# A change to a kernel

A Trainium2 kernel in raw Bass. Each change is traced through the code before it is run; then its result is given, and at the end why.

## The inputs

From the reference program:

~~~python
D_MODEL = 1024
BATCH = 1
SEQ = 512
DEPTH = 1
GRID_W = 64
WIN_H_MAX = 8
WIN_W = 16
ATTN_HEADS = 8
ATTN_HEAD_DIM = 64
ATTN_WIDTH = ATTN_HEADS * ATTN_HEAD_DIM
DN_HEADS = 4
DN_HEAD_DIM = 128
DN_WIDTH = DN_HEADS * DN_HEAD_DIM
DN_CONV = 5
DN_CHUNK = 64
D_MIX = ATTN_WIDTH + DN_WIDTH
IN_COLS = 3 * ATTN_WIDTH + 4 * DN_WIDTH + 4 * DN_HEADS
N_GROUPS = 8
EXPERTS_PER_GROUP = 8
N_EXPERTS = N_GROUPS * EXPERTS_PER_GROUP
TOP_K_IN_GROUP = 2
D_EXPERT = D_MODEL // 4
MOE_BLOCK = 256
EPS = 1e-6
ML_HEADS = 4
ML_HEAD_DIM = 256
ML_W = ML_HEADS * ML_HEAD_DIM
ML_CHUNK = 64
SC_W = D_MODEL
CONV_K = 3
SB_HEADS = 16
SB_HEAD_DIM = 64
SB_W = SB_HEADS * SB_HEAD_DIM
SB_BLOCK = 128
N_BRANCH = 3
D_FF = 4 * D_MODEL
SPLIT_SIZES = (ML_W, ML_W, ML_W, ML_W, ML_HEADS, ML_HEADS,
               SC_W, SC_W, SC_W,
               SB_W, SB_W, SB_W,
               D_MODEL, D_MODEL, D_MODEL)
N_IN = sum(SPLIT_SIZES)
_drawn_inputs = setup_inputs
def setup_inputs(seed=0):
    out = dict(first_inputs(seed))
    for name, value in second_inputs(seed + 1).items():
        if name != "x":
            out[name + "_2"] = value
    return out
def setup_inputs(seed=0):
    import zlib
    import numpy as np
    out = dict(_drawn_inputs(seed))
    spreads = {}
    factors = {'ln1_g': 2.751,
     'attn_q_norm_g': 3.846,
     'attn_k_norm_g': 4.367,
     'attn_out_norm_g': 11.996,
     'dn_out_norm_g': 5.118,
     'ln2_g': 3.954,
     'router_group_b': 6.877,
     'router_expert_b': 4.398,
     'ml_norm_g_2': 149.328,
     'norm_mlp_g_2': 10.296,
     'norm_final_g_2': 23.435,
     'conv_w_2': 2.881,
     'w_sc_proj_2': 2.892,
     'w_sb_proj_2': 4.328}
    for name, (base, spread) in spreads.items():
        noise = np.random.default_rng([zlib.crc32(name.encode()), seed]).standard_normal(out[name].shape)
        drawn = base * np.exp(spread * noise) if base else spread * noise
        out[name] = __import__('jax').numpy.asarray(drawn.astype(out[name].dtype))
    for name, factor in factors.items():
        out[name] = (out[name] * factor).astype(out[name].dtype)
    return out
~~~

## The kernel

This version passes the check below. Parts that the changes do not touch are left out, as marked.

~~~python
from contextlib import contextmanager
import numpy as np
import concourse.bass as bass
from concourse import mybir
F32 = mybir.dt.float32
F32R = mybir.dt.float32r
I32 = mybir.dt.int32
U32 = mybir.dt.uint32
ALU = mybir.AluOpType
ACT = mybir.ActivationFunctionType
X_AXIS = mybir.AxisListType.X
P = 128
T = 512
TT = T // P
D = 1024
KT = D // P
EPS = 1e-6
HA, DA = 8, 64
GW, GH = 64, T // 64
WIN = 16
KROWS = 2 * GH - 2
HD, DD = 4, 128
CONV = 5
NG, EG = 8, 8
NE = NG * EG
DE = 256
SLOTS = 2 * T
BLK = 64
HM, DM = 4, 256
HS, DS = 16, 64
DFF = 4 * D
UNIT = 2048
UC = UNIT // KT
RAW = 4
SPLIT = 2
BIG = 1e30
COLS = {}
_n = 0
for _name, _w in (("ln1", KT), ("qg", 1), ("kg", 1), ("attn_out", 4), ("dn_out", 1), ("ln2", KT), ("ln2_i", KT),
                  ("mix2", KT), ("ml", KT), ("mlp2", KT), ("conv", 12 * CONV), ("conv2", KT * 3)):
    COLS[_name] = _n
    _n += _w
NCOLS = _n
ROWS = {}
_n = 0
for _name, _w in (("a_log", 8), ("dt_bias", 8), ("rb", NG + NE), ("b_if", 8)):
    ROWS[_name] = _n
# ... lines 48 to 53 stand in the diff
         "ones": p >= 0 * f}
    return np.stack([m[k].astype(np.float32) for k in CONSTS], axis=1)
def build(nc, x_in, cols_in, rows_in, consts_in, bias_in, w_in, w_ab, w_out, w_router, w_gate, w_up, w_down,
          w_in2, w_gates2, w_ml, w_sc, w_sb, w_out2, w_up2, w_down2, gfin_in, out, upto=None, blk=BLK):
    stages = []
    BANK = 24
    holders = {}
    for i in range(3 * BANK):
        h = nc.alloc_semaphore(f"local{i}")
# ... lines 63 to 66 left out
    def local(name):
        k = len(stages)
        i = used.get(k, 0)
        used[k] = i + 1
        num = banks[k % 3][i]
        if num in holders:
            nc.release_semaphore(holders[num])
        holders[num] = nc.alloc_semaphore(name, num=num)
        return holders[num]
    def sem(name):
        return nc.alloc_semaphore(name)
# ... lines 78 to 86 left out
    o_w = o_p + 4608
    end = 229344
    KB = 1024
    def at(name, offset, shape, dt=F32):
        size = int(np.prod(shape[1:])) * 4
        assert offset % 32 == 0 and offset + size <= end, (name, offset, size, end)
        return nc.alloc_sbuf_tensor_at(name, shape, dt, offset=offset)
# ... lines 94 to 100 left out
    cols = at("cols", o_cols, [P, NCOLS])
    rows = at("rows", o_rows, [P, NROWS])
    assert o_rows + 4 * NROWS <= o_w
    act_hi = at("act_hi", o_a, [P, KT, T], F32R)
    act_lo = at("act_lo", o_a + 16 * KB, [P, KT, T], F32R)
    PS = nc.alloc_psum_tensor("PS", [P, 8, 512], F32)
    const = {n: consts[:, i, :] for i, n in enumerate(CONSTS)}
    ident, ones = const["ident"], const["ones"]
    def col(name, j=0):
        return cols[:, COLS[name] + j:COLS[name] + j + 1]
    def row(name, n):
# ... lines 112 to 114 left out
    raw_full = [sem(f"raw_full{i}") for i in range(RAW)]
    hi_ready, lo_ready = sem("hi_ready"), sem("lo_ready")
    pe_unit = sem("pe_unit")
    evac = {n: sem(f"{n}_evac") for n in ("act", "dve")}
    done = {n: sem(f"{n}_stage") for n in ("pe", "act", "dve", "pool")}
    steps = {n: sem(f"{n}_steps") for n in ("act", "dve", "pool")}
    passed = {n: sem(f"{n}_passed") for n in ("sp", "pe", "pool")}
    def pass_wait(eng, name):
        eng.sem_inc(passed[name], 1)
    s_load = sem("s_load")
    s_small = sem("s_small")
    small_uses = []
    s_out = sem("s_out")
    class Steps:
        def __init__(self, eng, name):
            self.eng, self.sem, self.n = eng, steps[name], 0
        def __call__(self, ins):
            ins.then_inc(self.sem, 1)
            self.n += 1
            return self.n
        def wait(self, n=None):
            self.eng.wait_ge(self.sem, self.n if n is None else n)
# ... lines 137 to 139 left out
    class Stream:
        n = 0
        left = {"act": 0, "dve": 0}
    def raw_slot(u):
        return u % RAW
    def load_unit(sp, u, u_reg, view, src):
# ... lines 146 to 151 left out
        dst = raw[:, raw_slot(u), :]
        if view:
            dst = dst.rearrange(view[0], **view[1])
        sp.dma_start(dst, src).then_inc(raw_full[raw_slot(u)], 16)
# ... lines 156 to 163 left out
    def split_hi(act, u, u_reg, uses, wide=False):
# ... lines 165 to 173 left out
        nc.scalar.activation(parts(u, wide)[0], raw[:, raw_slot(u), :], ACT.Copy).then_inc(hi_ready, 1)
# ... lines 175 to 182 left out
    def add_stage(**parts):
        if group:
            group[-1].append(parts)
        else:
            stages.append(parts)
# ... lines 188 to 196 left out
    def dense(tag, sources, mode, out_fn, by, acc_hi=act_hi, acc_lo=act_lo, loaded=0, lent=None, act_also=None, dve_also=None, pool_part=None):
# ... lines 198 to 263 left out
        def pe_part(pe):
# ... lines 265 to 267 left out
        def taker(eng, st, j):
            if half_of[j] is None:
                eng.wait_ge(pe_unit, u0 + j + 1)
                out_fn(eng, st, j, psum_of(j)).then_inc(evac[bys[j]], 1)
            elif half_of[j] == 1:
                eng.wait_ge(s_mid, mids[j])
                out_fn(eng, st, j, psum_of(j, 0), slice(0, 2)).then_inc(evac[bys[j]], 1)
                eng.wait_ge(pe_unit, u0 + j + 1)
                out_fn(eng, st, j, psum_of(j, 1), slice(2, 4)).then_inc(evac[bys[j]], 1)
# ... lines 277 to 284 left out
        def dve_part(dve, st):
            for j in range(n):
                u = u0 + j
                if bys[j] == "dve":
                    taker(dve, st, j)
                split_lo(dve, u + 2, u + 2)
                if dve_also:
                    dve_also(dve, st, j, counts[j])
        add_stage(sp=sp_part, pe=pe_part, act=act_part, dve=dve_part, **({"pool": pool_part} if pool_part else {}))
    def halves(w, c0, n):
# ... lines 295 to 301 stand in the diff
                for tt in range(TT):
                    last = nc.tensor.transpose(PS[:, bank + c % 8, tt * P:(tt + 1) * P], src_tile(tt, c), ident)
                last.then_inc(s_t, 1)
        s_h = local(f"{tag}_h")
        def act_part(act, st):
            for c in range(n_c):
# ... lines 308 to 314 stand in the diff
            for c in range(n_c):
                dve.wait_ge(s_h, c + 1)
                g = gain(c) if gain else 1.0
                nc.vector.scalar_tensor_tensor(dst_lo[:, c, :], PS[:, bank + c % 8, :], g, dst_hi[:, c, :].bitcast(F32),
                                               ALU.mult, ALU.subtract)
        add_stage(pe=pe_part, act=act_part, dve=dve_part)
    def normalise(tag, src, dst, ss, inv, width, scratch, eps_scale=None, extra=1.0):
        groups = src.shape[1]
        eps_scale = width if eps_scale is None else eps_scale
        s_sq, s_var, s_std = local(f"{tag}_sq"), local(f"{tag}_var"), local(f"{tag}_std")
        few = groups == TT and width == D
        chunks = 4
        gc = groups // chunks
        sc = scratch.rearrange("p (g w) -> p g w", w=width)
        def act_part(act, st):
            for i in range(chunks):
                if few:
                    if i < 2:
                        nc.scalar.activation(sc[:, i, :], src[:, i, :], ACT.Square, accum_out=ss[:, i:i + 1]).then_inc(s_sq, 1)
                else:
                    nc.scalar.activation(sc[:, i * gc:(i + 1) * gc, :], src[:, i * gc:(i + 1) * gc, :], ACT.Square).then_inc(s_sq, 1)
            act.wait_ge(s_var, 1)
            nc.scalar.activation(inv, ss, ACT.Sqrt).then_inc(s_std, 1)
        def dve_part(dve, st):
# ... lines 339 to 343 left out
            else:
                for i in range(chunks):
# ... lines 346 to 348 left out
            nc.vector.tensor_scalar(ss, ss, 1.0 / eps_scale, EPS, ALU.mult, ALU.add).then_inc(s_var, 1)
            dve.wait_ge(s_std, 1)
            st.then(nc.vector.reciprocal(inv, inv))
            if extra != 1.0:
                st.then(nc.vector.tensor_scalar(inv, inv, extra, None, ALU.mult))
            if few:
                for i in range(groups):
                    nc.vector.tensor_scalar(dst[:, i, :], src[:, i, :], inv[:, i:i + 1], None, ALU.mult)
            else:
# ... lines 358 to 364 stand in the diff
    stat_b = at("stat_b", o_w + 128, [P, 32])
    def first_sp(sp):
        for tt in range(TT):
            sp.dma_start(x[:, tt, :], xv[:, tt, :]).then_inc(s_load, 16)
        sp.dma_start(consts[:, :, :], consts_in).then_inc(s_load, 16)
        sp.dma_start(cols[:, :], cols_in).then_inc(s_load, 16)
        sp.dma_start(rows[:, :], rows_in).then_inc(s_load, 16)
    s_bias = sem("s_bias")
# ... lines 373 to 379 stand in the diff
            split_hi(act, u, u, 1)
    def first_dve(dve, st):
        dve.wait_ge(s_load, 7 * 16)
        for u in range(SPLIT):
            split_lo(dve, u, u)
    add_stage(sp=first_sp, act=first_act, dve=first_dve, pe=lambda pe: pe.wait_ge(s_load, 7 * 16), pool=first_pool)
    normalise("n1", x[:, :, :], xn[:, :, :], stat_a[:, 0:TT], stat_b[:, 0:TT], D, sq_b[:, :])
    transposes("t1", lambda tt, c: xn[:, tt, c * P:(c + 1) * P], lambda c: col("ln1", c))
    q_tok = at("q_tok", o_b, [P, TT, 512])
    k_tok = at("k_tok", o_b + 8 * KB, [P, TT, 512])
    v_tok = at("v_tok", o_b + 16 * KB, [P, TT, 512])
    qT = at("qT", o_b + 24 * KB, [P, 4, T])
    kT = at("kT", o_w, [P, 4, T])
    mix = at("mix", o_m, [P, KT, T])
    sq_a = at("sq_a", o_m, [P, 2, TT * 512])
    stat_q = at("stat_q", o_w + 36 * KB, [P, 4, 32])
# ... lines 396 to 410 stand in the diff
        prob = at("prob", o_b + 8 * KB, [P, DEEP, 512])
        probT = at("probT", o_m, [P, DEEP, TT, P])
        o_tok = at("o_tok", o_b, [P, TT, 512])
        mx = at("mx", o_w + 40 * KB, [P, 32])
# ... lines 415 to 455 stand in the diff
            values(N - 2)
            values(N - 1)
        def act_part(act, st):
            def copy(u):
# ... lines 460 to 471 stand in the diff
                exponentials(u + 1)
                if u:
                    copy(u - 2)
                    copy(u - 1)
            copy(N - 2)
            copy(N - 1)
        def dve_part(dve, st):
            def head_out(h):
                dve.wait_ge(s_exp, TT * (h + 1))
                st.then(nc.vector.reciprocal(rinv[:, TT * h:TT * (h + 1)], rsum[:, TT * h:TT * (h + 1)]))
                dve.wait_ge(s_av, TT * (h + 1))
                nc.vector.tensor_tensor(o_tok[:, :, h * DA:(h + 1) * DA],
                                        PS[:, 6 + h % 2, 0:TT * DA].rearrange("p (t e) -> p t e", e=DA),
                                        rinv[:, TT * h:TT * (h + 1)].rearrange("p (t e) -> p t e", e=1).broadcast_to([P, TT, DA]),
                                        ALU.mult).then_inc(s_o, 1)
            dve.wait_ge(s_bias, 16)
            for u in range(N):
                h, i = divmod(u, TT)
# ... lines 490 to 505 stand in the diff
    sq_o = at("sq_o", o_b + 16 * KB, [P, TT * 512])
    ab_w = at("ab_w", o_b + 25 * KB, [P, KT, 16])
    def load_small(tag, w_dram, w_f32):
        small_uses.append(tag)
        add_stage(pool=lambda pool, st: pool.dma_start(w_f32[:, :, :], w_dram).then_inc(s_small, 16))
# ... lines 511 to 517 stand in the diff
    ab_wl = at("ab_wl", o_b + 26 * KB, [P, KT, 16], F32R)
    o_s = o_w + 36 * KB
    ab = at("ab", o_s, [P, TT, 16])
    def small_product(tag, w_f32, w_hi, w_lo, w_rows, n, dst):
        landed = (small_uses.index(tag) + 1) * 16
        s_wh, s_wl, s_p, s_r = local(f"{tag}_wh"), local(f"{tag}_wl"), local(f"{tag}_p"), local(f"{tag}_r")
        def act_part(act, st):
            act.wait_ge(s_small, landed)
            nc.scalar.activation(w_hi[:, :, :], w_f32[:, :, :], ACT.Copy).then_inc(s_wh, 1)
        def dve_part(dve, st):
# ... lines 528 to 532 left out
            nc.vector.tensor_copy(dst, PS[:, 6, 0:TT * n].rearrange("p (t n) -> p t n", n=n))
        def pe_part(pe):
# ... lines 535 to 543 left out
        add_stage(act=act_part, dve=dve_part, pe=pe_part)
    ab_rows = at("ab_rows", o_b + 27 * KB, [P, T])
    small_product("ab", ab_w, ab_wh, ab_wl, ab_rows, 16, ab[:, :, :])
    def dn_out_fn(eng, st, j, ps, ms=None):
# ... lines 548 to 566 left out
    def conv_stage():
        s_pads, s_c, s_g0, s_g1 = local("pads"), local("cv_c"), local("cv_g0"), local("cv_g1")
        def pool_part(pool, st):
            nc.gpsimd.memset(conv_in[:, :, 0:2], 0.0)
            nc.gpsimd.memset(conv_in[:, :, T + 2:T + 4], 0.0).then_inc(s_pads, 1)
        def convolve(dve, st, j):
            tiles = (2 * j, 2 * j + 1)
            for i in tiles:
                st(nc.vector.tensor_scalar(conv_o[:, i, :], conv_in[:, i, 0:T], col("conv", i * CONV), None, ALU.mult))
            for w in range(1, CONV):
                for i in tiles:
                    st.wait(st.n - 1 if w < CONV - 1 or i == tiles[0] else st.n)
                    last = nc.vector.scalar_tensor_tensor(conv_o[:, i, :], conv_in[:, i, w:w + T], col("conv", i * CONV + w),
                                                          conv_o[:, i, :], ALU.mult, ALU.add)
# ... lines 581 to 584 left out
        def dve_also(dve, st, j, left):
# ... lines 586 to 590 left out
            elif j <= 6:
                dve.wait_ge(evac["act"], left - 1)
# ... lines 593 to 598 left out
        def act_also(act, st, j, left):
            if j == 0:
                act.wait_ge(s_g0, 2)
                nc.scalar.activation(rates[:, :], row("a_log", 8), ACT.Exp).then_inc(s_g1, 1)
                nc.scalar.activation(t_c[:, :, :], t_b[:, :, :], ACT.Exp, scale=-1.0).then_inc(s_g1, 1)
                nc.scalar.activation(b_log[:, :, :], b_abs[:, :, :], ACT.Exp, scale=-1.0).then_inc(s_g1, 1)
                act.wait_ge(s_g1, 3)
                nc.scalar.activation(t_c[:, :, :], t_c[:, :, :], ACT.Ln, bias=1.0).then_inc(s_g1, 1)
                nc.scalar.activation(b_log[:, :, :], b_log[:, :, :], ACT.Ln, bias=1.0).then_inc(s_g1, 1)
# ... lines 608 to 618 left out
    def to_tokens():
        s_t, s_c = local("dt_t"), local("dt_c")
        def pe_part(pe):
# ... lines 622 to 629 left out
        def act_part(act, st):
            for u in range(3 * TT):
                act.wait_ge(s_t, u + 1)
                dst = (dq_tok, dk_tok, dv_tok)[u // TT]
                nc.scalar.activation(dst[:, u % TT, :], PS[:, u % 8, :], ACT.Copy).then_inc(s_c, 1)
        def pool_part(pool, st):
            for i, (n, m) in enumerate((("gt", -FAR), ("lt", -FAR), ("le", FAR), ("ge", FAR))):
                nc.gpsimd.tensor_scalar(far[:, i, :], const[n], m, -m, ALU.mult, ALU.add)
            nc.gpsimd.tensor_scalar(off16[:, :], const["diag16"], -1.0, 1.0, ALU.mult, ALU.add)
        add_stage(pe=pe_part, act=act_part, pool=pool_part)
# ... lines 640 to 659 left out
    def grams():
        s_g, s_gk = local("gr_g"), local("gr_gk")
        def pe_part(pe):
            for b, (rhs) in enumerate((dkT, dqT)):
                for h in range(HD):
                    for tt in range(TT):
# ... lines 666 to 668 left out
                        bank = (4 * b + h) % 6
# ... lines 670 to 679 left out
        def dve_part(dve, st):
# ... lines 681 to 688 left out
        add_stage(pe=pe_part, act=act_part, dve=dve_part)
# ... lines 690 to 707 left out
    def beta_exp():
        s_e = local("be_e")
        def act_part(act, st):
            nc.scalar.activation(t_a[:, :, :], gc[:, :, :], ACT.Exp).then_inc(s_e, 1)
        def dve_part(dve, st):
            dve.wait_ge(s_e, 1)
            nc.vector.tensor_tensor(bexp[:, :, :], t_a[:, :, :], beta[:, :, :], ALU.mult)
        add_stage(act=act_part, dve=dve_part)
    beta_exp()
    def delta():
# ... lines 718 to 811 left out
        def pe_part(pe):
# ... lines 813 to 829 left out
        def take(eng, who, a, s, hb):
# ... lines 831 to 835 left out
            for dst, how, b in mine:
                ps = PS[:, 3 * hb + b, :]
                out = flat(dst, hb)
                if who == "act":
                    nc.scalar.activation(out, ps, ACT.Copy).then_inc(s_ea, 1)
# ... lines 841 to 844 left out
                else:
                    nc.vector.scalar_tensor_tensor(dst[:, hb, :, :], ps.rearrange("p (a b) -> p a b", b=P), -1.0,
                                                   middle(ident, TT), ALU.mult, ALU.add).then_inc(s_ev, 1)
# ... lines 848 to 854 left out
        def act_decay(act, a, hb):
            act.wait_ge(s_dr, 2 * a.b + hb + 1)
            for tt in range(TT):
                last = nc.scalar.activation(a.lo_m[:, hb, tt, :], a.lo_m[:, hb, tt, :], ACT.Exp, scale=-1.0,
                                            bias=lnb[:, tt, a.dh[hb]:a.dh[hb] + 1])
            last.then_inc(s_de, 1)
        def act_query(act, a, hb):
            act.wait_ge(s_qr, 2 * a.b + hb + 1)
            nc.scalar.activation(flat(a.qkT, hb), flat(a.qkT, hb), ACT.Exp)
            nc.scalar.activation(flat(a.qeT, hb), PS[:, 6 + hb, :], ACT.Exp).then_inc(s_qe, 1)
        def act_last(act, a):
# ... lines 866 to 868 left out
            nc.scalar.activation(kdsc[:, e, :], kdsc[:, e, :], ACT.Exp).then_inc(s_kx, 1)
# ... lines 870 to 935 left out
        def dve_state(dve, a, n):
# ... lines 937 to 939 left out
            for hb in range(2):
# ... lines 941 to 947 left out
                dst = dn_o[:, tt, h * DD:(h + 1) * DD]
                if a.d == 0:
                    nc.vector.tensor_copy(dst, PS[:, 6 + hb, P:2 * P]).then_inc(s_oo, 1)
                else:
                    nc.vector.tensor_tensor(dst, dst, PS[:, 6 + hb, P:2 * P], ALU.add).then_inc(s_oo, 1)
        def dve_part(dve, st):
# ... lines 954 to 983 left out
        def pool_part(pool, st):
            for a in batches:
                for hb, h in enumerate(a.heads):
                    pool.wait_ge(s_qe, 2 * a.b + hb + 1)
                    nc.gpsimd.tensor_tensor(flat(a.qeT, hb), flat(a.qeT, hb), dqT[:, h, :], ALU.mult)
                    nc.gpsimd.tensor_tensor(flat(a.qkT, hb), flat(a.qkT, hb), KQ[:, h, :], ALU.mult).then_inc(s_qq, 1)
        add_stage(pool=pool_part, pe=pe_part, act=act_part, dve=dve_part)
# ... lines 991 to 996 left out
    def gate_z():
# ... lines 998 to 1000 left out
        def dve_part(dve, st):
            dve.wait_ge(s_z, 1)
            nc.vector.tensor_tensor(dn_n[:, :, :], dn_n[:, :, :], dn_z[:, :, :], ALU.mult)
        add_stage(act=act_part, dve=dve_part)
# ... lines 1005 to 1007 left out
    def split_into(tag, src, hi, lo):
        s_h = local(f"{tag}_h")
        def act_part(act, st):
            for c in range(0, KT, 2):
                nc.scalar.activation(hi[:, c:c + 2, :], src[:, c:c + 2, :], ACT.Copy).then_inc(s_h, 1)
        def dve_part(dve, st):
            for c in range(0, KT, 2):
                dve.wait_ge(s_h, c // 2 + 1)
                nc.vector.tensor_tensor(lo[:, c:c + 2, :], src[:, c:c + 2, :], hi[:, c:c + 2, :].bitcast(F32), ALU.subtract)
        add_stage(act=act_part, dve=dve_part)
# ... lines 1018 to 1037 left out
    KOV = SLOTS // blk
# ... lines 1039 to 1042 left out
    table = at("table", o_b + 15 * KB, [P, KOV, NE])
# ... lines 1044 to 1054 left out
    def route():
# ... lines 1056 to 1062 left out
        def pool_part(pool, st):
            nc.gpsimd.iota(iota[:, :], pattern=[[1, SLOTS]], base=0, channel_multiplier=0,
                           allow_small_or_imprecise_dtypes=True).then_inc(s_i, 1)
        def act_part(act, st):
            act.wait_ge(s_e0, 1)
            nc.scalar.activation(eg, tmp8, ACT.Exp).then_inc(s_e1, 1)
            act.wait_ge(s_e0, 2)
            nc.scalar.activation(e21, den, ACT.Exp).then_inc(s_e1, 1)
        def dve_part(dve, st):
# ... lines 1072 to 1123 left out
            kk = iota[:, 0:KOV].rearrange("p (k e) -> p k e", e=1).broadcast_to([P, KOV, NE])
# ... lines 1125 to 1135 left out
        def pe_part(pe):
# ... lines 1137 to 1145 left out
        add_stage(pool=pool_part, act=act_part, dve=dve_part, pe=pe_part)
# ... lines 1147 to 1152 left out
    def select():
        s_h, s_first = local("sl_h"), local("sl_first")
# ... lines 1155 to 1157 left out
        def dve_part(dve, st):
# ... lines 1159 to 1167 left out
        def pool_part(pool, st):
            for tt in range(TT - 1):
                nc.gpsimd.tensor_scalar(sel_t[:, tt, :], iota[:, :], dest[:, 0, tt:tt + 1], None, ALU.is_equal).then_inc(s_first, 1)
        add_stage(act=act_part, dve=dve_part, pool=pool_part)
    select()
    def sort_tokens():
        s_b, s_e = local("so_b"), local("so_e")
        def pool_part(pool, st):
            nc.gpsimd.memset(sorted_h[:, :, SLOTS:SLOTS + blk], 0.0)
        def pe_part(pe):
            for u in range(2 * KT):
                c, half = divmod(u, 2)
# ... lines 1180 to 1186 left out
        def act_part(act, st):
            for u in range(2 * KT):
                c, half = divmod(u, 2)
                act.wait_ge(s_b, u + 1)
                nc.scalar.activation(sorted_h[:, c, half * 512:(half + 1) * 512], PS[:, u % 8, :], ACT.Copy,
                                     scale=col("ln2_i", c)).then_inc(s_e, 1)
        add_stage(pool=pool_part, pe=pe_part, act=act_part)
# ... lines 1194 to 1205 left out
    def experts():
# ... lines 1207 to 1238 left out
        last = At(NE // BODY, 0)
# ... lines 1240 to 1270 left out
        def pool_part(pool, st):
            nc.gpsimd.memset(st_hi[:, :, :, blk:P].bitcast(F32), 0.0)
            nc.gpsimd.memset(st_lo[:, :, :, blk:P].bitcast(F32), 0.0).then_inc(s_z, 1)
            def body(a):
                if a.had(2):
                    pool.wait_ge(pe_unit, a.e * 3 + (u0 - 5) if not a.first or a.e > 2 else u0 + 2)
                b = a.p % 2
                n = pool.value_load(start_i[0:1, bass.ds(a.e, 1)], min_val=0, max_val=SLOTS)
                src = sorted_h[:, :, bass.ds(n, blk)]
                nc.gpsimd.tensor_copy(st_hi[:, b, :, 0:blk], src).then_inc(s_cp, 1)
                pool.wait_ge(s_cp, a.e + 1)
                pass_wait(pool, "pool")
                nc.gpsimd.tensor_tensor(st_lo[:, b, :, 0:blk], src, st_hi[:, b, :, 0:blk].bitcast(F32), ALU.subtract).then_inc(s_stat, 1)
            each(pool, body)
# ... lines 1285 to 1305 left out
        def pe_part(pe):
# ... lines 1307 to 1338 left out
        def y_out(eng, a, half, s_y):
# ... lines 1340 to 1344 left out
            src, dst = PS[0:blk, 3 + 2 * b + half, :], y_sb[0:blk, slot, c]
# ... lines 1346 to 1369 left out
        def dve_part(dve, st):
# ... lines 1371 to 1388 left out
        add_stage(sp=sp_part, pool=pool_part, pe=pe_part, act=act_part, dve=dve_part)
# ... lines 1390 to 1396 left out
    def extra_blocks():
# ... lines 1398 to 1427 left out
        def pool_part(pool, st):
            def body(k):
                pool.wait_ge(s_gu, k + 1)
                n = pool.value_load(over_i[0:1, 1, bass.ds(k, 1)], min_val=0, max_val=SLOTS)
                nc.gpsimd.tensor_copy(ov_st[:, :, :], sorted_h[:, :, bass.ds(n, blk)]).then_inc(s_st, 1)
            each(pool, body)
        def pe_part(pe):
# ... lines 1435 to 1463 left out
        def dve_part(dve, st):
# ... lines 1465 to 1472 left out
        add_stage(sp=sp_part, pool=pool_part, pe=pe_part, act=act_part, dve=dve_part)
# ... lines 1474 to 1476 left out
    def combine():
        s_gather, s_go = [sem(f"cb_g{tt}") for tt in range(TT)], sem("cb_go")
        def sp_part(sp):
            sp.drain().then_inc(s_go, 1)
        def pool_part(pool, st):
            for i in range(4):
                pool.wait_ge(y_store[i], NE // 4 * 16)
            pool.wait_ge(s_go, 1)
            for tt in range(TT):
                for k in range(2):
                    pool.indirect_dma_start(y_rows[:, k, tt, :], None, y_sorted[0:SLOTS, :],
                                            bass.IndirectOffsetOnAxis(ap=dest_u[:, k, tt:tt + 1], axis=0)).then_inc(s_gather[tt], 16)
        def dve_part(dve, st):
# ... lines 1490 to 1494 left out
        add_stage(sp=sp_part, pool=pool_part, dve=dve_part)
# ... lines 1496 to 1502 left out
    def hidden(tag, gain, also=lambda: None):
# ... lines 1504 to 1531 left out
    def ml_out(eng, st, j, ps, ms=None):
# ... lines 1533 to 1547 left out
    def ml_rows():
        s_a, s_e, s_l, s_t, s_r, s_b, s_f = (local("mr_" + n) for n in ("a", "e", "l", "t", "r", "b", "f"))
        def pool_part(pool, st):
            nc.gpsimd.memset(v_aug[:, :, :, DM:VA], 1.0)
        def dve_part(dve, st):
# ... lines 1553 to 1574 left out
        def act_part(act, st):
            act.wait_ge(s_a, 1)
            nc.scalar.activation(lt[:, :, :], lt[:, :, :], ACT.Exp, scale=-1.0).then_inc(s_e, 1)
            act.wait_ge(s_e, 1)
            nc.scalar.activation(lt[:, :, :], lt[:, :, :], ACT.Ln, bias=1.0).then_inc(s_e, 1)
            act.wait_ge(s_b, 2)
            for h in range(HM):
                nc.scalar.activation(Rb[:, h, :], PS[:, 2 + h, :], ACT.Copy).then_inc(s_f, 1)
# ... lines 1583 to 1585 left out
        def pe_part(pe):
# ... lines 1587 to 1599 left out
        add_stage(pool=pool_part, dve=dve_part, act=act_part, pe=pe_part)
    ml_rows()
    def ml_keys():
        s_t, s_c = local("mk_t"), local("mk_c")
        def pe_part(pe):
# ... lines 1605 to 1611 left out
        def act_part(act, st):
            for u in range(TT * HM):
                tt, h = divmod(u, HM)
                act.wait_ge(s_t, u + 1)
                nc.scalar.activation(kw[:, tt, h * DM:(h + 1) * DM], PS[:, u % 7, 0:DM], ACT.Copy, scale=wst[:, tt, h:h + 1]).then_inc(s_c, 1)
        add_stage(pe=pe_part, act=act_part)
# ... lines 1618 to 1623 left out
    def ml_pair(pair):
# ... lines 1625 to 1627 left out
        def pe_part(pe):
# ... lines 1629 to 1653 left out
        def act_part(act, st):
            for hb, h in enumerate(heads):
# ... lines 1656 to 1659 left out
                nc.scalar.activation(flat(sT, hb), flat(sT, hb), ACT.Exp, scale=-1.0).then_inc(s_ex, 1)
        def dve_part(dve, st):
# ... lines 1662 to 1695 left out
        add_stage(pe=pe_part, act=act_part, dve=dve_part)
# ... lines 1697 to 1711 left out
    def merge_with(sig, first, split=False):
# ... lines 1713 to 1731 left out
    def branches():
# ... lines 1733 to 1744 left out
                st(V.tensor_scalar(sc_c[:, c, :], sc_z[:, c, 0:T], col("conv2", 3 * c), None, ALU.mult))
# ... lines 1746 to 1748 left out
                    st(V.scalar_tensor_tensor(sc_c[:, c, :], sc_z[:, c, w:w + T], col("conv2", 3 * c + w), sc_c[:, c, :], ALU.mult, ALU.add))
# ... lines 1750 to 1753 left out
        def copy_to(dst, scale=1.0):
# ... lines 1755 to 1769 left out
        dense("branches", sources, modes, lambda eng, st, j, ps, *ms: fns[j](eng, st, js[j], ps, *ms), bys, his, los,
              pool_part=lambda pool, st: nc.gpsimd.memset(sc_z[:, :, 0:2], 0.0).then_inc(s_pad, 1))
# ... lines 1772 to 1782 left out
    def stick():
# ... lines 1784 to 1791 left out
        def pe_part(pe):
# ... lines 1793 to 1833 left out
        def act_part(act, st):
            def copy(h):
# ... lines 1836 to 1838 left out
                nc.scalar.activation(z_of(h)[:, T:NZ], zps[:, T:NZ], ACT.Copy).then_inc(s_zc, 1)
            def logs(h):
                act.wait_ge(s_ab, h + 1)
                nc.scalar.activation(l_of(h), l_of(h), ACT.Exp, scale=-1.0).then_inc(s_e, 1)
                act.wait_ge(s_e, h + 1)
                nc.scalar.activation(l_of(h), l_of(h), ACT.Ln, bias=1.0).then_inc(s_ln, 1)
            def weights(h):
                act.wait_ge(s_arg, h + 1)
                nc.scalar.activation(z_of(h), z_of(h), ACT.Exp).then_inc(s_A, 1)
            def out_y(h):
                act.wait_ge(s_av, h + 1)
                nc.scalar.activation(by_tok[:, :, h * DS:(h + 1) * DS], PS[:, 6 + h % 2, 0:TT * DS].rearrange("p (t e) -> p t e", e=DS),
                                     ACT.Copy).then_inc(s_y, 1)
# ... lines 1852 to 1866 left out
        def dve_part(dve, st):
# ... lines 1868 to 1894 left out
        add_stage(pe=pe_part, act=act_part, dve=dve_part)
# ... lines 1896 to 1902 left out
    def mlp():
# ... lines 1904 to 1921 left out
        def sp_part(sp):
            def body(c):
                for j in range(8):
                    s, u, _ = num(c, j)
                    if j < 4:
                        src = w_up2[:, bass.ds(c * D + j * UC, UC)].rearrange("(c p) n -> p c n", p=P)
                    else:
                        p, hf = divmod(j - 4, 2)
                        src = w_down2[bass.ds(c * D + hf * 512, 512), p * 512:(p + 1) * 512].rearrange("(c p) n -> p c n", p=P)
                    load_unit(sp, s, u, ("p (c n) -> p c n", dict(c=KT if j < 4 else KT // 2)), src)
            each(sp, body)
        def pe_part(pe):
# ... lines 1934 to 1988 left out
        def dve_part(dve, st):
# ... lines 1990 to 2011 left out
        add_stage(sp=sp_part, pe=pe_part, act=act_part, dve=dve_part)
# ... lines 2013 to 2015 left out
    s_gf = sem("gfin")
    normalise("nf", x[:, :, :], xn3[:, :, :], stat3[:, 0, :], stat3[:, 1, :], D, sq3[:, :])
    add_stage(pool=lambda pool, st: pool.dma_start(gfin[:, :], gfin_in).then_inc(s_gf, 16))
    s_fin = sem("fin")
# ... lines 2020 to 2022 left out
        for tt in range(TT):
            nc.vector.tensor_tensor(xn3[:, tt, :], xn3[:, tt, :], gfin[:, :], ALU.mult).then_inc(s_fin, 1)
    def final_sp(sp):
        for tt in range(TT):
# ... lines 2027 to 2029 left out
    add_stage(dve=final_dve, sp=final_sp)
    return_stages = stages if upto is None else stages[:upto]
    def close(eng, name, k):
        eng.drain().then_inc(done[name], 1)
# ... lines 2034 to 2073 left out
def lay_out(a):
    f = np.float32
    def by_partition(v, n):
        return np.asarray(v, f).reshape(n, P).T
    def by_rows(w):
        return w.reshape(KT, P, -1).transpose(1, 0, 2).copy()
    c = np.zeros((P, NCOLS), f)
    def put(name, block):
        c[:, COLS[name]:COLS[name] + block.shape[1]] = block
    put("ln1", by_partition(a["ln1_g"][0], KT))
    put("qg", np.concatenate([a["attn_q_norm_g"][0]] * 2)[:, None])
    put("kg", np.concatenate([a["attn_k_norm_g"][0]] * 2)[:, None])
    put("attn_out", by_partition(a["attn_out_norm_g"][0], 4))
    put("dn_out", np.asarray(a["dn_out_norm_g"][0])[:, None])
    put("ln2", by_partition(a["ln2_g"][0], KT))
    put("ln2_i", np.asarray(a["ln2_g"][0]).reshape(P, KT))
    put("mix2", by_partition(a["norm_mix_g_2"][0], KT))
    put("ml", by_partition(a["ml_norm_g_2"][0], KT))
    put("mlp2", by_partition(a["norm_mlp_g_2"][0], KT))
    put("conv", np.asarray(a["dn_conv_w"][0]).reshape(CONV, 12, P).transpose(2, 1, 0).reshape(P, 12 * CONV))
    put("conv2", np.asarray(a["conv_w_2"][0]).reshape(3, KT, P).transpose(2, 1, 0).reshape(P, 3 * KT))
    r = np.concatenate([np.asarray(a["dn_a_log"]).reshape(-1), np.asarray(a["dn_dt_bias"]).reshape(-1),
# ... lines 2096 to 2109 stand in the diff
        "x": np.asarray(a["x"]), "cols": c, "rows": np.broadcast_to(r, (P, NROWS)).copy(), "consts": constant_matrices(),
        "bias": bias, "w_in": w_in, "w_ab": by_rows(w_in[:, -16:]), "w_out": np.asarray(a["w_out"][0]),
        "w_router": by_rows(np.concatenate([np.asarray(a["router_group_w"][0]), np.asarray(a["router_expert_w"][0])], axis=1)),
        "w_gate": np.asarray(a["expert_w_gate"][0]), "w_up": np.asarray(a["expert_w_up"][0]), "w_down": np.asarray(a["expert_w_down"][0]),
        "w_in2": w_in2, "w_gates2": by_rows(w_in2[:, g0:g0 + 2 * HM]),
        "w_ml": np.asarray(a["w_ml_proj_2"][0]), "w_sc": np.asarray(a["w_sc_proj_2"][0]), "w_sb": np.asarray(a["w_sb_proj_2"][0]),
        "w_out2": np.asarray(a["w_out_2"][0]), "w_up2": np.asarray(a["w_up_2"][0]), "w_down2": np.asarray(a["w_down_2"][0]),
        "gfin": np.broadcast_to(np.asarray(a["norm_final_g_2"]), (P, D)).copy(),
    }
def kernel(**inputs):
# ... lines 2120 to 2123 left out
    args = [nc.dram_tensor(f"in_{n}", v.shape, F32, kind="ExternalInput").ap() for n, v in arrays.items()]
# ... lines 2125 to 2128 left out
~~~

## The check

Each version is built for the chip and then run in the instruction-level simulator with its race detector on. The run must end, and the outputs must be finite and agree with the reference within bounds. A version can fail by a data race, a semaphore race, a deadlock, NaN or inf, wrong values, a read of memory that it has not written, or a refusal by the build. The simulator fills memory that was never written with NaN and refuses most reads of bytes that still belong to an earlier tile. The race detector takes semaphore waits and drains, with what follows from them, as order. Queue order serves between TensorE's matmuls and transposes, except in the row-tile case below; on another engine it does not order a compute instruction's write after an earlier compute instruction's read, whatever the distance. It also counts as data races, when nothing orders them, two engines on one PSUM bank and 32-partition quadrant, reads included; two matmuls from different row tiles of one tiling mode into one bank and quadrant; and two Pool instructions in which different Q7 cores both read or both write the same 16 partitions, the cores being counted from each operand's start partition. A wait on an engine's compute instruction covers its earlier compute instructions. Most reads of SBUF or PSUM bytes last written under another tensor's name are refused, padding included.

## Change 1, to the kernel above

~~~diff
--- before.py
+++ after.py
@@ -48,6 +48,8 @@
     _n += _w
 NROWS = _n
 CONSTS = ("ident", "le", "ge", "lt", "gt", "diag16", "ones")
+KEY_FROM, KEY_N = (0, 1, 3, 5), (3, 4, 4, 3)
+BIAS_OF, BIAS_AT = (0, 1, 1, 2), (0, 192, 448, 640)
 def constant_matrices():
     p, f = np.arange(P)[:, None], np.arange(P)[None, :]
     m = {"ident": p == f, "le": p <= f, "ge": p >= f, "lt": p < f, "gt": p > f, "diag16": p // 16 == f // 16,
@@ -295,7 +297,7 @@
         return [w[r * 512:(r + 1) * 512, c0 + 512 * p:c0 + 512 * (p + 1)] for p in range(n // 2) for r in range(2)]
     def slabs(w, c0, n):
         return [w[:, c0 + UC * j:c0 + UC * (j + 1)] for j in range(n)]
-    def transposes(tag, src_tile, gain, n_c=KT, dst_hi=act_hi, dst_lo=act_lo, dst_f32=None, bank=0):
+    def transposes(tag, src_tile, gain, n_c=KT, dst_hi=act_hi, dst_lo=act_lo, dst_f32=None, bank=0, placed=None):
         s_t = local(f"{tag}_t")
         def pe_part(pe):
             for c in range(n_c):
@@ -308,7 +310,10 @@
                 act.wait_ge(s_t, c + 1)
                 dst = dst_f32[:, c, :] if dst_f32 is not None else dst_hi[:, c, :]
                 g = gain(c) if gain else 1.0
-                nc.scalar.activation(dst, PS[:, bank + c % 8, :], ACT.Copy, scale=g).then_inc(s_h, 1)
+                src = PS[:, bank + c % 8, :]
+                if placed:
+                    dst, src = placed(dst), src.rearrange("p (b r c) -> p b r c", r=GH, c=8)
+                nc.scalar.activation(dst, src, ACT.Copy, scale=g).then_inc(s_h, 1)
         def dve_part(dve, st):
             if dst_f32 is not None:
                 return
@@ -358,7 +363,7 @@
                 nc.vector.tensor_tensor(dst, src, inv.rearrange("p (g w) -> p g w", w=1).broadcast_to([P, groups, width]), ALU.mult)
         add_stage(act=act_part, dve=dve_part)
     xv = x_in.rearrange("o (t p) d -> p (o t) d", p=P)
-    attn_bias = at("attn_bias", o_w + 8 * KB, [P, HA, KROWS, GW])
+    attn_bias = at("attn_bias", o_w + 8 * KB, [P, HA, BIAS_AT[-1]])
     xn = at("xn", o_b, [P, TT, D])
     sq_b = at("sq_b", o_m, [P, TT * D])
     stat_a = at("stat_a", o_w, [P, 32])
@@ -373,7 +378,7 @@
     def first_pool(pool, st):
         pool.wait_ge(s_load, 7 * 16)
     def load_bias(pool, st):
-        pool.dma_start(attn_bias[:, :, :, :], bias_in).then_inc(s_bias, 16)
+        pool.dma_start(attn_bias[:, :, :], bias_in).then_inc(s_bias, 16)
     def first_act(act, st):
         act.wait_ge(s_load, 7 * 16)
         for u in range(SPLIT):
@@ -396,15 +401,29 @@
     qkv = [q_tok, k_tok, v_tok]
     def qkv_out(eng, st, j, ps, ms):
         return nc.scalar.activation(qkv[j // 2][:, ms, :], ps, ACT.Copy)
+    def by_block(row):
+        return row.rearrange("p (r b c) -> p b r c", r=GH, c=8)
     dense("qkv", halves(w_in, 0, 6), "token", qkv_out, "act", pool_part=load_bias)
+    qkv_left = Stream.left["act"]
+    v_rows = nc.dram_tensor("v_rows", [T, HA * DA], F32).ap()
+    s_v = [sem("v_out"), sem("v_in")]
+    def v_sp(sp):
+        sp.wait_ge(evac["act"], qkv_left)
+        sp.dma_start(v_rows.rearrange("(t p) d -> p t d", p=P), v_tok[:, :, :]).then_inc(s_v[0], 16)
+        sp.wait_ge(s_v[0], 16)
+        rows_by_block = v_rows.rearrange("(r b c) d -> b r c d", r=GH, c=8)
+        for b in range(8):
+            half = slice(64 * (b % 2), 64 * (b % 2) + 64)
+            sp.dma_start(v_tok[half, b // 2, :].rearrange("(r c) d -> r c d", c=8), rows_by_block[b]).then_inc(s_v[1], 16)
+    add_stage(sp=v_sp)
     def heads64(t):
         return t[:, :, :].rearrange("p t (h e) -> p (t h) e", e=DA)
     with together():
         normalise("nq", heads64(q_tok), heads64(q_tok), stat_q[:, 0, :], stat_q[:, 1, :], DA, sq_a[:, 0, :], extra=DA ** -0.5)
         normalise("nk", heads64(k_tok), heads64(k_tok), stat_q[:, 2, :], stat_q[:, 3, :], DA, sq_a[:, 1, :])
     with together():
-        transposes("tq", lambda tt, c: q_tok[:, tt, c * P:(c + 1) * P], lambda c: col("qg"), n_c=4, dst_f32=qT)
-        transposes("tk", lambda tt, c: k_tok[:, tt, c * P:(c + 1) * P], lambda c: col("kg"), n_c=4, dst_f32=kT, bank=4)
+        transposes("tq", lambda tt, c: q_tok[:, tt, c * P:(c + 1) * P], lambda c: col("qg"), n_c=4, dst_f32=qT, placed=by_block)
+        transposes("tk", lambda tt, c: k_tok[:, tt, c * P:(c + 1) * P], lambda c: col("kg"), n_c=4, dst_f32=kT, placed=by_block, bank=4)
     def attention():
         DEEP = 4
         logit = at("logit", o_m + 8 * KB, [P, DEEP, 512])
@@ -415,41 +434,59 @@
         nmx = at("nmx", o_w + 40 * KB + 128, [P, 32])
         rsum = at("rsum", o_w + 40 * KB + 256, [P, 32])
         rinv = at("rinv", o_w + 40 * KB + 384, [P, 32])
+        s_zero = local("a_zero")
         s_logit, s_max, s_exp = local("a_logit"), local("a_max"), local("a_exp")
         s_pt, s_pts, s_av, s_o = local("a_pt"), local("a_pts"), local("a_av"), local("a_o")
         N = HA * TT
+        def keys(i):
+            return slice(64 * KEY_FROM[i], 64 * (KEY_FROM[i] + KEY_N[i]))
+        def offset(i):
+            return 64 * KEY_FROM[i] % P
+        def chunks(i):
+            return range(64 * KEY_FROM[i] // P, -(-64 * (KEY_FROM[i] + KEY_N[i]) // P))
+        def pool_part(pool, st):
+            for i in range(TT):
+                if offset(i):
+                    nc.gpsimd.memset(prob[:, i, 0:offset(i)], 0.0)
+                end = offset(i) + 64 * KEY_N[i]
+                if end % P:
+                    nc.gpsimd.memset(prob[:, i, end:end + 64], 0.0)
+            pool.drain().then_inc(s_zero, 1)
         def pe_part(pe):
             def logits(u):
                 h, i = divmod(u, TT)
                 if u >= DEEP:
                     pe.wait_ge(s_max, u - DEEP + 1)
                 r = slice((h % 2) * DA, (h % 2) * DA + DA)
-                nc.tensor.matmul(PS[:, u % DEEP, :], qT[r, h // 2, i * P:(i + 1) * P], kT[r, h // 2, :],
+                nc.tensor.matmul(PS[:, u % DEEP, 0:64 * KEY_N[i]], qT[r, h // 2, i * P:(i + 1) * P], kT[r, h // 2, keys(i)],
                                  start=True, stop=True).then_inc(s_logit, 1)
             def turn(u):
                 pe.wait_ge(s_exp, u + 1)
                 if u >= 2:
                     pe.wait_ge(s_pts, u - 1)
-                for kt in range(TT):
-                    last = nc.tensor.transpose(PS[:, 4 + u % 2, kt * P:(kt + 1) * P], prob[:, u % DEEP, kt * P:(kt + 1) * P], ident)
+                for k in range(len(chunks(u % TT))):
+                    last = nc.tensor.transpose(PS[:, 4 + u % 2, k * P:(k + 1) * P], prob[:, u % DEEP, k * P:(k + 1) * P], ident)
                 last.then_inc(s_pt, 1)
             def values(u):
                 h, i = divmod(u, TT)
                 pe.wait_ge(s_pts, u + 1)
                 if i == 0 and h >= 2:
                     pe.wait_ge(s_o, h - 1)
-                for kt in range(TT):
-                    last = nc.tensor.matmul(PS[:, 6 + h % 2, i * DA:(i + 1) * DA], probT[:, u % DEEP, kt, :],
-                                            v_tok[:, kt, h * DA:(h + 1) * DA], start=(kt == 0), stop=(kt == TT - 1))
+                ks = chunks(i)
+                for k, kt in enumerate(ks):
+                    last = nc.tensor.matmul(PS[:, 6 + h % 2, i * DA:(i + 1) * DA], probT[:, u % DEEP, k, :],
+                                            v_tok[:, kt, h * DA:(h + 1) * DA], start=(k == 0), stop=(k == len(ks) - 1))
                 last.then_inc(s_av, 1)
-            logits(0)
-            logits(1)
+            for u in range(DEEP):
+                logits(u)
+            pe.wait_ge(s_zero, 1)
+            pe.wait_ge(s_v[1], 8 * 16)
             for u in range(0, N, 2):
-                if u + 2 < N:
-                    logits(u + 2)
-                    logits(u + 3)
                 turn(u)
                 turn(u + 1)
+                if u + DEEP < N:
+                    logits(u + DEEP)
+                    logits(u + DEEP + 1)
                 if u:
                     values(u - 2)
                     values(u - 1)
@@ -460,12 +497,15 @@
                 act.wait_ge(s_pt, u + 1)
                 if u >= DEEP:
                     act.wait_ge(s_av, u - DEEP + 1)
-                nc.scalar.activation(probT[:, u % DEEP, :, :].rearrange("p a b -> p (a b)"), PS[:, 4 + u % 2, :], ACT.Copy).then_inc(s_pts, 1)
+                n = len(chunks(u % TT))
+                nc.scalar.activation(probT[:, u % DEEP, 0:n, :].rearrange("p a b -> p (a b)"), PS[:, 4 + u % 2, 0:n * P], ACT.Copy).then_inc(s_pts, 1)
             def exponentials(u):
                 act.wait_ge(s_max, u + 1)
                 if u >= DEEP:
                     act.wait_ge(s_pt, u - DEEP + 1)
-                nc.scalar.activation(prob[:, u % DEEP, :], logit[:, u % DEEP, :], ACT.Exp, bias=nmx[:, u:u + 1],
+                i = u % TT
+                n = 64 * KEY_N[i]
+                nc.scalar.activation(prob[:, i, offset(i):offset(i) + n], logit[:, u % DEEP, 0:n], ACT.Exp, bias=nmx[:, u:u + 1],
                                      accum_out=rsum[:, u:u + 1]).then_inc(s_exp, 1)
             for u in range(0, N, 2):
                 exponentials(u)
@@ -490,16 +530,16 @@
                 dve.wait_ge(s_logit, u + 1)
                 if u >= DEEP:
                     dve.wait_ge(s_exp, u - DEEP + 1)
-                k0 = KROWS // 2 - 1 - 2 * i
+                n = 64 * KEY_N[i]
                 st.then(nc.vector.tensor_tensor_reduce(
-                    out=logit[:, u % DEEP, :], in0=PS[:, u % DEEP, :],
-                    in1=attn_bias[:, h, k0:k0 + GH, :].rearrange("p r c -> p (r c)"),
+                    out=logit[:, u % DEEP, 0:n], in0=PS[:, u % DEEP, 0:n],
+                    in1=attn_bias[:, h, BIAS_AT[BIAS_OF[i]]:BIAS_AT[BIAS_OF[i]] + n],
                     scale=1.0, scalar=-3e38, op0=ALU.add, op1=ALU.max, accum_out=mx[:, u:u + 1]))
                 nc.vector.tensor_scalar(nmx[:, u:u + 1], mx[:, u:u + 1], -1.0, None, ALU.mult).then_inc(s_max, 1)
                 if u % TT == 3 and u >= 7:
                     head_out((u - 7) // TT)
             head_out(HA - 1)
-        add_stage(pe=pe_part, act=act_part, dve=dve_part)
+        add_stage(pe=pe_part, act=act_part, dve=dve_part, pool=pool_part)
         return o_tok
     o_tok = attention()
     attn_n = at("attn_n", o_b + 8 * KB, [P, TT, 512])
@@ -511,7 +551,7 @@
     with together():
         load_small("ab", w_ab, ab_w)
         normalise("nao", o_tok[:, :, :], attn_n[:, :, :], stat_q[:, 0, 0:TT], stat_q[:, 1, 0:TT], 512, sq_o[:, :])
-    transposes("tao", lambda tt, c: attn_n[:, tt, c * P:(c + 1) * P], lambda c: col("attn_out", c), n_c=4, dst_f32=mix)
+    transposes("tao", lambda tt, c: attn_n[:, tt, c * P:(c + 1) * P], lambda c: col("attn_out", c), n_c=4, dst_f32=mix, placed=by_block)
     conv_in = at("conv_in", o_b, [P, 12, T + CONV - 1])
     z_tok = at("z_tok", o_w, [P, TT, 512])
     ab_wh = at("ab_wh", o_b + 25 * KB + 512, [P, KT, 16], F32R)
@@ -2096,14 +2136,18 @@
                         np.asarray(a["router_group_b"]).reshape(-1), np.asarray(a["router_expert_b"]).reshape(-1),
                         np.asarray(a["b_if_2"]).reshape(-1)]).astype(f)
     rpb = np.asarray(a["attn_rpb"][0])
-    r2, qc = np.divmod(np.arange(P), GW)
-    kk, kc = np.arange(KROWS), np.arange(GW)
-    first = np.clip(qc - WIN // 2, 0, GW - WIN)
-    inside = (kc[None] >= first[:, None]) & (kc[None] < first[:, None] + WIN)
-    ro = kk[None] + 1 - r2[:, None]
-    co = np.clip(kc[None] - qc[:, None] + WIN - 1, 0, 2 * WIN - 2)
-    table = rpb[:, ro[:, :, None], co[:, None, :]].transpose(1, 0, 2, 3)
-    bias = np.where(inside[:, None, None, :], table, f(-BIG)).astype(f)
+    bias = np.empty((P, HA, BIAS_AT[-1]), f)
+    row, c8 = np.divmod(np.arange(64), 8)
+    for i in (0, 1, 3):
+        qc = np.concatenate([8 * (2 * i + b) + c8 for b in range(2)])
+        kc = np.concatenate([8 * (KEY_FROM[i] + b) + c8 for b in range(KEY_N[i])])
+        qr, kr = np.tile(row, 2), np.tile(row, KEY_N[i])
+        first = np.clip(qc - WIN // 2, 0, GW - WIN)
+        inside = (kc[None] >= first[:, None]) & (kc[None] < first[:, None] + WIN)
+        ro = kr[None] - qr[:, None] + GH - 1
+        co = np.clip(kc[None] - qc[:, None] + WIN - 1, 0, 2 * WIN - 2)
+        at = BIAS_AT[BIAS_OF[i]]
+        bias[:, :, at:at + len(kc)] = np.where(inside[:, None, :], rpb[:, ro, co].transpose(1, 0, 2), f(-BIG))
     w_in, w_in2 = np.asarray(a["w_in"][0]), np.asarray(a["w_in_2"][0])
     g0 = 4 * D
     return {
~~~

### Trace

1. Hunks in order:
   - Tables `KEY_FROM`, `KEY_N`, `BIAS_OF` and `BIAS_AT` are added.
   - `transposes` gains `placed`, a reordered view for the ACT evacuation.
   - `attn_bias` shrinks to [P, 8, 640], and its DMA operand becomes 3-D.
   - A `v_sp` stage is added. SP waits on `evac["act"]`, stores `v_tok` to DRAM `v_rows`, and reloads it in block order. Semaphores are `s_v[0]` and `s_v[1]`.
   - `tq`, `tk` and later `tao` use `placed=by_block`.
   - `attention` uses 192 or 256 keys per query tile. Pool zeroes the gaps in `prob` and signals `s_zero`. The PE issue order changes, and the widths of the PSUM reads and of `logit` and `probT` shrink.
   - The host bias is rebuilt.

2. Key ranges. Blocks are 8 columns by 8 rows, or 64 tokens.
   - Tile 0 covers query columns 0..15. Window starts are clip(qc-8, 0, 48), so 0..7, and keys reach column 22: blocks 0..2, `KEY_N` 3.
   - Tile 1 covers columns 16..31: keys 8..38, blocks 1..4.
   - Tile 2 covers columns 32..47: keys 24..54, blocks 3..6.
   - Tile 3 covers columns 48..63: starts 40..48, keys 40..63, blocks 5..7.
   - The key tables agree. Bias for i=2 shares i=1's slot. Relative to the first key column (24 against 8), the queries shift by 16 as well, and neither tile is clipped, so sharing is right. Widths 192, 256 and 192 end at 640.

3. Are all chunks of `prob` defined when transposed?
   - i=0: offset 0, end 192, memset 192:256, chunks 0,1.
   - i=1: offset 64, end 320, memsets 0:64 and 320:384, chunks 0..2.
   - i=2: the same offsets, chunks 1..3.
   - i=3: offset 64, end 256, memset 0:64, chunks 2,3.
   - Exponentials fill exactly the middle. `pool.drain().then_inc(s_zero, 1)` precedes the PE's `wait_ge(s_zero, 1)`, which precedes the first `turn`. Each written slot `i = u % TT` equals the `u % DEEP` that is read. Closed.

4. Does the new PE order block? `logits(0..3)` need nothing.
   - At u=0, `turn(0)` and `turn(1)` need `s_exp` 1 and 2, which follow from `s_max`. Then `logits(4)` needs `s_max` 1.
   - At u=2, `turn(2)` waits for `s_pts` 1, and ACT issues copies 0 and 1 after exponentials 2 and 3, which need logits 2 and 3, already issued. `values(0)` follows.
   - At u=16, exponentials 16 and 17 need logits issued at u=12, and `s_pt` 14 comes from the previous trip.
   - At u=30, no logits remain, and turns 30 and 31 use logits 30 and 31, issued at u=26. No cycle.
   - Logit banks 0..3 are re-entered only after `s_max`, so changing row tiles between heads is ordered too.

5. The placed copies. The source view is "p (b r c) -> p b r c", while the destination is "p (r b c) -> p b r c" for `by_block`. In `transposes`, `placed(dst)` therefore writes r,b,c order from b,r,c source order.
   - Is that the wrong direction for q? `by_block` on the destination takes natural flat index r*64+b*8+c, and the source is read as flat b*64+r*8+c. That would turn block order into natural order, as `tao` needs.
   - For `tq` and `tk` the source is natural token order (r b c), yet it is also viewed as (b r c). With r=8, b=8, c=8, the map sends source flat (i,j,c) to destination flat (j,i,c). That is a swap of two 8-long axes and its own inverse, so it works in both directions. Closed.

6. `v_sp` addressing. The destination is `v_tok[half, b // 2, :].rearrange("(r c) d -> r c d", c=8)`, whose second dimension steps one whole partition. The Trainium skill (DMA rules for kernel authors) states that an SBUF-side pattern with a non-leading dimension stepping partitions builds and runs but addresses inside dim 0's partition. Whether the builder merges r and c into one 64-partition dimension is not printed. This is a real risk without a certain outcome.

7. `v_sp` waiting. SP executes `sp.wait_ge(evac["act"], qkv_left)` after its qkv loads and before any later dense load. Can ACT finish the six qkv units without a later load?
   - `first_sp` is printed whole: four `x` pieces, `consts`, `cols` and `rows`, which is 7 transfers. It loads no weight unit, yet `first_act` splits units 0 and 1. Those units must therefore come from the qkv `sp_part`, so a dense loads its own units from u0, in line with the default `loaded=0`.
   - The qkv dense has `halves(w_in, 0, 6)`, 3*2 = 6 units, 0..5.
   - The printed `dve_part` calls `split_lo(dve, u + 2, u + 2)` for every j with no guard. At j=4 it splits unit 6, and at j=5 unit 7. The first stage's splits of units 0 and 1 are the start of this same run-ahead of two. The ACT loop is left out, but `split_lo` on unit 6 needs its high part, and only `split_hi` on ACT makes it.

8. Follow ACT at the end of qkv. At j=4 it reaches `split_hi` of unit 6, in raw slot 6 % 4 = 2, which reads data signalled by `raw_full[2]`. Unit 6 belongs to the next dense, after attention. Formerly SP ran straight on to that dense and could load it while ACT was still in qkv. Now SP reaches `v_sp` first and waits for the full `qkv_left`, including unit 5's evacuation by `taker(act, st, 5)`. ACT issues that evacuation only after the j=4 split of unit 6. SP waits for ACT's last qkv evacuation, and ACT waits for a load queued behind SP's wait.

9. Could an unseen prefetch break the cycle? It would need the qkv `sp_part` to load past its six units. `loaded=0` by default and per-dense sources speak against it, but lines 198 to 263 are left out. The reload stage has no other engine to issue unit 6.

10. Other new accesses. `v_rows` is written, then read after `s_v[0]` reaches 16. The PE waits for `s_v[1]` at 128, the total of eight DMAs. These orders are sound.

11. Weighing. The attention arithmetic and the `prob` gaps close. The SP queue's new wait, placed ahead of the next dense's unit 6, forms a cycle on every schedule if loads are per dense, and it comes before the doubtful `v_tok` addressing. The forecast is a hang in the qkv stage.

Verdict before the run: it deadlocks (chance of passing: 27 in 100).

### Result

The version was refused by the build.

~~~text
AssertionError: Cannot rearrange SBTensorHandle or PSumTensorHandle across different partitions
  line 2170, in kernel: build(nc, *args)
  line 2078, in build: @block.sync
  line 2082, in _: stage["sp"](sp)
  line 417, in v_sp: sp.dma_start(v_tok[half, b // 2, :].rearrange("(r c) d -> r c d", c=8), rows_by_block[b]).then_inc(s_v[1], 16)
~~~

## Trying a fix

Step 6: the refusal names `v_sp`'s `v_tok[half, b // 2, :].rearrange("(r c) d -> r c d", c=8)`. The blocking must sit between DRAM tensors, so SBUF keeps its partition dimension. Steps 7 and 8 likely hide a second fault; Pool, not SP, has to carry the wait.

~~~diff
--- before.py
+++ after.py
@@ -408,13 +408,16 @@
     v_rows = nc.dram_tensor("v_rows", [T, HA * DA], F32).ap()
     s_v = [sem("v_out"), sem("v_in")]
-    def v_sp(sp):
-        sp.wait_ge(evac["act"], qkv_left)
-        sp.dma_start(v_rows.rearrange("(t p) d -> p t d", p=P), v_tok[:, :, :]).then_inc(s_v[0], 16)
-        sp.wait_ge(s_v[0], 16)
+    v_blocks = nc.dram_tensor("v_blocks", [T, HA * DA], F32).ap()
+    def v_pool(pool, st):
+        pool.wait_ge(evac["act"], qkv_left)
+        pool.dma_start(v_rows.rearrange("(t p) d -> p t d", p=P), v_tok[:, :, :]).then_inc(s_v[0], 16)
+        pool.wait_ge(s_v[0], 16)
         rows_by_block = v_rows.rearrange("(r b c) d -> b r c d", r=GH, c=8)
+        blocks = v_blocks.rearrange("(b r c) d -> b r c d", r=GH, c=8)
         for b in range(8):
-            half = slice(64 * (b % 2), 64 * (b % 2) + 64)
-            sp.dma_start(v_tok[half, b // 2, :].rearrange("(r c) d -> r c d", c=8), rows_by_block[b]).then_inc(s_v[1], 16)
-    add_stage(sp=v_sp)
+            pool.dma_start(blocks[b], rows_by_block[b]).then_inc(s_v[1], 16)
+        pool.wait_ge(s_v[1], 8 * 16)
+        pool.dma_start(v_tok[:, :, :], v_blocks.rearrange("(t p) d -> p t d", p=P)).then_inc(s_v[1], 16)
+    add_stage(pool=v_pool)
     def heads64(t):
         return t[:, :, :].rearrange("p t (h e) -> p (t h) e", e=DA)
@@ -481,5 +484,5 @@
                 logits(u)
             pe.wait_ge(s_zero, 1)
-            pe.wait_ge(s_v[1], 8 * 16)
+            pe.wait_ge(s_v[1], 9 * 16)
             for u in range(0, N, 2):
                 turn(u)
~~~

No SBUF operand is split across partitions: `v_blocks` row 64*b + 8*r + c lands in tile b // 2, half b % 2, as before. Eight copies bring `s_v[1]` to 128 and the reload to 144, which the PE awaits. SP can go on to unit 6. New risks are Pool's DRAM-to-DRAM copies and stage ordering in left-out lines; faults hidden later in the new attention also count, but its printed arithmetic closes, so a pass is more likely than not. Chance of passing: 70 in 100.

The patched version passed the check.

The run confirms that the refusal is gone and that the final 144 count is reached; the patched version was not run on a chip. The patch cures the fault and keeps the blocked attention. It costs a second DRAM tensor and another DRAM pass. The blocking did not have to sit between DRAM tensors: sixty-four eight-row DMAs straight from `v_rows` into `v_tok` were another place to mend. Moving the work to Pool guessed at left-out lines and was not tested alone, so the suspected cycle stays unproven.

## Why change 1 failed

The rule that decides is the builder's own: a `rearrange` of a raw Bass SBUF or PSUM tensor (`SBTensorHandle` or `PSumTensorHandle` in the message) may not regroup its partition axis, so a regrouping of tokens belongs on the DRAM side or in separate DMAs. Before the change no DMA touched these rows. `qkv_out` wrote `v_tok` in natural token order, and the PE read it from SBUF in that order, so nothing had to be regrouped across partitions.

On a chip. The build refuses this version, so no program exists and nothing reaches a chip.

The trace in hindsight. Step 6 quoted the right line, and a rule of the skill under which such a pattern builds and mis-addresses; here the `rearrange` was refused before that could apply. The step left it at "Whether the builder merges r and c into one 64-partition dimension is not printed". The call itself asks for partitions as two axes of 8, which was reason enough to expect a failure, by a refusal or by wrong addresses.

Step 11 then ranked a cycle above it. A refusal while the program is being built comes before any wait can block, so the ranking was wrong even if the cycle exists. Steps 7 and 8 made the cycle certain only under an assumption about when units are loaded, which step 9 admitted. No run shows that cycle. The patched version cannot have it, since the store, the copies and the reload are on Pool and SP carries no `qkv_left` wait.

Step 4 has a small slip that leaves its conclusion standing. `s_pt` 14 comes from `turn(13)`, which the PE issues in the trip at u=12, two trips before u=16 and not in the previous one.

To carry over. When a change permutes tokens across SBUF partitions with a DMA, check every SBUF-side `rearrange` for a split of the partition axis before tracing semaphores. An operand that the builder can refuse ranks ahead of any suspected hang.
